# A change to a kernel

A Trainium2 kernel in Tile. Each change is traced through the code before it is run; then its result is given, and at the end why.

## The inputs

From the reference program:

~~~python
D_MODEL = 1024
BATCH = 1
SEQ = 256
DEPTH = 1
ATT_Q_HEADS = 8
ATT_KV_HEADS = 2
ATT_HEAD_DIM = 64
WINDOW = 128
ATT_BLOCK = 128
GLA_HEADS = 4
GLA_DK = 64
GLA_DV = 128
GLA_GATE_RANK = 16
GLA_GATE_NORMALIZER = 16.0
GLA_CHUNK = 64
N_EXPERTS = 32
TOP_K = 4
D_EXPERT = 1024
SWIGLU_LIMIT = 7.0
SWIGLU_ALPHA = 1.702
MOE_BLOCK = 128
NORM_EPS = 1e-6
ATT_WIDTH = ATT_Q_HEADS * ATT_HEAD_DIM
ATT_KV_WIDTH = ATT_KV_HEADS * ATT_HEAD_DIM
GLA_K_WIDTH = GLA_HEADS * GLA_DK
GLA_V_WIDTH = GLA_HEADS * GLA_DV
MIX_WIDTH = ATT_WIDTH + GLA_V_WIDTH
IN_SPLITS = (ATT_WIDTH, ATT_KV_WIDTH, ATT_KV_WIDTH, GLA_K_WIDTH, GLA_K_WIDTH, GLA_V_WIDTH, GLA_V_WIDTH, GLA_GATE_RANK)
IN_WIDTH = 2 * ATT_WIDTH + 2 * ATT_KV_WIDTH + 2 * GLA_K_WIDTH + 2 * GLA_V_WIDTH + GLA_GATE_RANK - ATT_WIDTH
D_FF = 2816
A_HEADS = 8
A_HEAD_DIM = 64
A_WIDTH = A_HEADS * A_HEAD_DIM
MOBA_BLOCK = 256
MOBA_TOPK = 3
Q_CHUNK = 64
G_GROUPS = 8
G_CHUNK = 128
G_WIDTH = 512
G_GROUP_DIM = G_WIDTH // G_GROUPS
def setup_inputs(seed=0):
    out = dict(first_inputs(seed))
    for name, value in second_inputs(seed + 1).items():
        if name != "x":
            out[name + "_2"] = value
    return out
def setup_inputs(seed=0):
    import zlib
    import numpy as np
    out = dict(_drawn_inputs(seed))
    spreads = {}
    factors = {'g_post_mix': 4.626,
     'g_post_ffn': 8.0,
     'g_gla_norm': 2.715,
     'sinks': 4.359,
     'b_router': 3.606,
     'b_mlp1': 7.807,
     'b_mlp2': 8.0,
     'ffn1_norm_2': 2.792,
     'mix_norm_2': 2.812,
     'gmlp_ln_g_2': 8.0,
     'gmlp_ln_b_2': 45.82,
     'gmlp_b_s_2': 3.798,
     'b_gate_2': 8.0,
     'ffn2_norm_2': 3.149}
    for name, (base, spread) in spreads.items():
        noise = np.random.default_rng([zlib.crc32(name.encode()), seed]).standard_normal(out[name].shape)
        drawn = base * np.exp(spread * noise) if base else spread * noise
        out[name] = __import__('jax').numpy.asarray(drawn.astype(out[name].dtype))
    for name, factor in factors.items():
        out[name] = (out[name] * factor).astype(out[name].dtype)
    return out
~~~

## The kernel

This version passes the check below. Parts that the changes do not touch are left out, as marked.

~~~python
from contextlib import ExitStack
import numpy as np
import concourse.bass as bass
import concourse.tile as tile
from concourse import mybir
from concourse.bass import ds
from concourse._compat import with_exitstack
F32 = mybir.dt.float32
F32R = mybir.dt.float32r
BF16 = mybir.dt.bfloat16
I32 = mybir.dt.int32
U32 = mybir.dt.uint32
AF = mybir.ActivationFunctionType
OP = mybir.AluOpType
# ... lines 15 to 40 left out
def body(ctx: ExitStack, tc: tile.TileContext, I, out, dbg=None, n_experts=NE):
# ... lines 42 to 46 left out
    const = ctx.enter_context(tc.tile_pool(name="const", bufs=1))
# ... lines 48 to 61 left out
    FC = S4.enter_context(tc.tile_pool(name="first", bufs=1, side="right"))
# ... lines 63 to 68 left out
    def wps(name):
        if len(banks) == 1:
            return banks["w"].tile([128, 512], F32, name=name, tag="w")
        tags = banks["tags"]
        tags.append(tags.pop(0))
        return banks["w"].tile([128, 512], F32, name=name, tag=tags[-1], bufs=1)
# ... lines 75 to 85 left out
    def load_more():
        while state["loaded"] < len(chunks) and slots:
            i = state["loaded"]
            s = slots.pop(0)
            if i >= s[2]:
                continue
# ... lines 92 to 97 left out
            for _ in range(small_at.get(i, 0)):
                if small:
                    nc.sync.dma_start(*small.pop(0))
    def raw(key):
        return tiles[where[key]]
    def done(key):
        slots.append(slot_of[where[key]])
        load_more()
# ... lines 106 to 116 left out
    def add_ada(i, k):
        add(("ada", i, k), (flat(2048), w_ada[k * 128:(k + 1) * 128, i * 2048:(i + 1) * 2048]))
# ... lines 119 to 204 left out
    ones = const.tile([128, 128], F32, name="ones")
# ... lines 206 to 208 left out
    nc.vector.memset(ones, 1.0)
    nc.vector.memset(avg, 1.0 / D)
    pat = [[1, 128]]
    nc.gpsimd.affine_select(ident, ones, pat, OP.is_equal, 0.0, base=0, channel_multiplier=-1)
    nc.gpsimd.affine_select(upper, ones, pat, OP.is_ge, 0.0, base=0, channel_multiplier=-1)
# ... lines 214 to 253 left out
    def split(pool, src, shape, name, tag, bufs, hi_view=None):
        hi = pool.tile(shape, F32R, name=name + "h", tag=tag + "h", bufs=bufs)
        lo = pool.tile(shape, F32R, name=name + "l", tag=tag + "l", bufs=bufs)
        nc.scalar.activation(hi, src, AF.Copy)
        nc.vector.tensor_tensor(lo, src, hi.bitcast(F32), op=OP.subtract)
        return hi, lo
    def mm3(ps, wl, xl, nk, first=True, k0=0):
        (wh, wo), (xh, xo) = wl, xl
        for k in range(nk):
            for a, b in ((wh(k), xh[:, k0 + k, :]), (wh(k), xo[:, k0 + k, :]), (wo(k), xh[:, k0 + k, :])):
                nc.tensor.matmul(ps, a, b, start=first, stop=False, skip_group_check=True)
                first = False
# ... lines 266 to 280 left out
    def rsqrt_of(pool, ss, n, scale):
# ... lines 282 to 284 left out
        nc.scalar.activation(y, ss, AF.Sqrt, scale=scale, bias=eps_t[:, 0:1])
        nc.vector.tensor_scalar(v, ss, scale, EPS, op0=OP.mult, op1=OP.add)
# ... lines 287 to 295 left out
    class Rstd:
# ... lines 297 to 299 left out
        def add(self, c, square):
# ... lines 301 to 303 left out
            nc.tensor.matmul(self.p[32 * g:32 * g + 32, :T], avg, square, start=(c < 4), stop=(c >= 4),
                             tile_position=(0, 32 * g), skip_group_check=True)
# ... lines 306 to 326 left out
        def rows_sb(self):
            rs = self.pool.tile([128, T], F32, name="rs", tag="rs", bufs=1)
            nc.scalar.activation(rs, self.rows(), AF.Copy)
            return rs
    def down3(banks, w, xh, xl, first):
        wh, wl = w
        for c in range(KD):
            o = banks[c // 2][:, (c % 2) * 256:(c % 2) * 256 + 256]
            cs = slice(c * 128, (c + 1) * 128)
            f = first and c % 2 == 0
# ... lines 337 to 342 left out
    class Units:
# ... lines 344 to 349 left out
        def high_to(self, n):
            while self.highs < min(n, len(self.items)):
# ... lines 352 to 356 left out
                else:
                    both = self.pool.tile([128, 2048], F32R, name="u", tag=f"{self.tag}{self.highs % self.bufs}", bufs=1)
                    hi, self.low_of[self.highs] = both[:, 0:1024], both[:, 1024:2048]
                nc.scalar.activation(hi if spec is None else spec(hi), view(raw(key)), AF.Copy)
                self.got[self.highs] = hi
                self.highs += 1
        def emit_to(self, n):
            while self.lows < min(n, len(self.items)):
# ... lines 365 to 372 left out
                nc.vector.tensor_tensor(vl, view(raw(key)), vh.bitcast(F32), op=OP.subtract)
                self.got[self.lows] = (hi, lo)
                self.lows += 1
                if last:
                    done(key)
        def get(self, i):
            self.high_to(i + 1 + self.ahead + self.high)
            self.emit_to(i + 1 + self.ahead)
            return self.got.pop(i)
# ... lines 382 to 404 left out
    class Normed:
# ... lines 406 to 410 left out
        def high(self, c0, c1, x=None):
            for c in range(c0, c1):
                nc.scalar.activation(self.hi[:, c, :], self.x[:, c, :] if x is None else x[:, c - c0, :], AF.Copy,
                                     scale=self.gain(c))
# ... lines 415 to 424 left out
    class Pipe:
        def __init__(self):
            self.steps = []
        def start(self, g):
            if next(g, self) is not self:
                self.steps.append(g)
        def tick(self):
            self.steps = [g for g in self.steps if next(g, self) is not self]
        def drain(self):
            while self.steps:
                self.tick()
    class Attention:
        def __init__(self, pool, bank, qT, kT, v, mask, scale, sink, hi, lo):
            self.pool, self.bank, self.qT, self.kT, self.v, self.mask = pool, bank, qT, kT, v, mask
            self.scale, self.sink, self.hi, self.lo = scale, sink, hi, lo
        def step(self, i):
# ... lines 441 to 458 left out
            if self.sink is None:
                nc.vector.scalar_tensor_tensor(nm, m, -1.0, self.scale[:, :, None].to_broadcast([128, 2, 2]),
# ... lines 461 to 465 left out
                nc.vector.tensor_scalar(nm, m, -1.0, None, op0=OP.mult)
            yield
            if self.sink is not None:
                nc.scalar.activation(es, es, AF.Exp)
            for h, b, sl in parts:
                nc.scalar.activation(S[:, h, sl], ps[h][:, sl], AF.Exp, bias=nm[:, b, h:h + 1],
                                     scale=0.125 if self.scale is None else self.scale[:, b:b + 1],
                                     accum_out=l[:, b, h:h + 1])
            yield
            if self.sink is not None:
                nc.vector.tensor_tensor(l, l, es, op=OP.add)
            nc.vector.reciprocal(rl, l)
            yield
            for h, b, sl in parts:
                nc.scalar.activation(S[:, h, sl], S[:, h, sl], AF.Copy, scale=rl[:, b, h:h + 1])
            yield
            PT = pool.tile([128, 2, 3, 128], F32, name="PT", tag="PT", bufs=1)
            for h in range(2):
                pt = wps("ptp")
                for s in range(3):
                    transpose(pt[:, s * 128:(s + 1) * 128], S[:, h, s * 128:(s + 1) * 128])
                nc.scalar.activation(PT[:, h], pt[:, :384].rearrange("p (s q) -> p s q", s=3), AF.Copy)
            yield
            po = self.bank("pvo")
            for b in range(2):
                for s in range(2):
                    o = po[64 * s:64 * s + 64, :]
                    v = self.v(i, s, b)
                    if b == 0:
                        nc.tensor.matmul(o[:, 0:256], v, PT[:, s, 0:2, :], start=True, stop=False, skip_group_check=True)
                    else:
                        nc.tensor.matmul(o[:, 128:256], v, PT[:, s, 2, :], start=False, stop=True,
                                         skip_group_check=True)
            yield
            nc.scalar.activation(self.hi[:, i, :], po[:, :T], AF.Copy)
            nc.vector.tensor_tensor(self.lo[:, i, :], po[:, :T], self.hi[:, i, :].bitcast(F32), op=OP.subtract)
    def gain_row(dst, i):
        for q in range(2):
            p = wps("gp")
            for c in range(4):
                nc.tensor.matmul(p[:, c * 128:(c + 1) * 128], gs[:, i, 4 * q + c:4 * q + c + 1].to_broadcast([128, 128]),
                                 ident, start=(c == 0), stop=(c == 3), skip_group_check=True)
            yield
            nc.scalar.activation(dst[q], p, AF.Copy)
    modT = const.tile([128, 48], F32, name="modT")
    vT = const.tile([128, 128], F32, name="vT")
    gs = const.tile([128, 4, 8], F32, name="gs")
    lbias = const.tile([128, NE], F32, name="lbias")
    xT = xpool.tile([128, KD, T], F32, name="xT", tag="xb")
    def whole(j):
        return lambda t: t.rearrange("p (k n) -> p k n", n=256)[:, :, j * 128:(j + 1) * 128]
    def k128(t):
        return t.rearrange("p (k n) -> p k n", n=128)
    def k264(t):
        return t.rearrange("p (k s n) -> p k s n", s=2, n=64)
    with ExitStack() as ph:
        P = ph.enter_context(tc.tile_pool(name="pre", bufs=1, side="right"))
        pipe = Pipe()
        mixh = P.tile([128, 8, T], F32R, name="mixh")
        mixl = P.tile([128, 8, T], F32R, name="mixl")
        S0 = ph.enter_context(ExitStack())
        h1h = h1.tile([128, KD, T], F32R, name="h1h")
        h1l = h1.tile([128, KD, T], F32R, name="h1l")
        sq = E.tile([128, KD, T], F32, name="sq")
        p = acc("cp")
        nc.tensor.transpose(p[:, 0:32], cvec, ident[0:32, 0:32])
        cT = P.tile([128, 8], F32, name="cT")
        nc.vector.tensor_copy(cT, p[:, 0:8])
        ce = P.tile([128, 8], F32, name="ce")
        nc.scalar.activation(ce, cT, AF.Sigmoid)
        cpad = P.tile([128, KD, 32], F32, name="cpad")
        nc.vector.memset(cpad, 0.0)
        nc.vector.tensor_tensor(cpad[:, :, 0], cT, ce, op=OP.mult)
        ps = [wps("xp") for _ in range(4)]
        for b in range(2):
            for c in range(KD):
                transpose(ps[c // 2][:, (c % 2) * 256 + b * 128:(c % 2) * 256 + b * 128 + 128],
                          x_tok[:, b, c * 128:(c + 1) * 128])
        for q in range(4):
            v = ps[q].rearrange("p (a t) -> p a t", a=2)
# ... lines 546 to 551 stand in the diff
            p = modp[i]
            for k in ks:
                w = raw(("ada", i, k))
                for g in range(4):
                    nc.tensor.matmul(p[32 * g:32 * g + 32, :], cpad[:, k, :], w[:, g * 512:(g + 1) * 512],
                                     start=(k == 0), stop=(k == KD - 1), tile_position=(0, 32 * g))
                done(("ada", i, k))
        def modulated(i):
            ms = P.tile([128, 512], F32, name="ms", tag="ms", bufs=1)
            nc.vector.tensor_copy(ms, modp.pop(i))
            yield
            pt = wps("modt")
            for b in range(4):
                transpose(pt[:, b * 128:(b + 1) * 128], ms[:, b * 128:(b + 1) * 128])
            yield
            r0 = row["b_ada"] + 16 * i
            nc.vector.tensor_tensor(modT[:, 16 * i:16 * i + 16].rearrange("p (g b) -> p b g", g=4),
                                    pt.rearrange("p (b g r) -> p b g r", b=4, g=4)[:, :, :, 0],
                                    vT[:, r0:r0 + 16].rearrange("p (g b) -> p b g", g=4), op=OP.add)
        U = Units(Y, 3, 2)
        def k264(t):
            return t.rearrange("p (k s n) -> p k s n", s=2, n=64)
        for j in range(2):
            for a in range(2):
                U.plan(("q", j), (lambda a: lambda t: t.rearrange("p (k s h n) -> p k s h n", s=2, h=2, n=64)[:, :, :, a, :])(a),
                       a == 1, k264)
        for j in (2, 4, 3, 5, 6, 7, 8):
            for a in range(2):
                U.plan(("in", j), whole(a), a == 1, k128)
        st = Rstd(E, acc)
        modulate(0, range(0, 2))
        for c in range(KD):
            st.add(c, sq[:, c, :])
        st.part_out()
        modulate(0, range(2, 3))
        st.tokens()
        modulate(0, range(3, 4))
        rs = st.rows()
        xn = sq
        for c in range(0, KD, 2):
            nc.vector.tensor_tensor(xn[:, c:c + 2, :], xT[:, c:c + 2, :], rs[:, None, :].to_broadcast([128, 2, T]),
                                    op=OP.mult)
        slots.append((xpool, "xb", state["moe_start"]))
        load_more()
        p = acc("vp")
        transpose(p[:, 0:128], vecs)
        nc.vector.tensor_copy(vT, p[:, 0:128])
        modulate(0, range(4, KD))
        U.high_to(2)
        pipe.start(modulated(0))
        pipe.drain()
        dump("mod0", modT[:, 0:16])
        nc.vector.scalar_tensor_tensor(gs[:, 0, :], modT[:, 8:16], 1.0, vT[:, 0:8], op0=OP.add, op1=OP.mult)
        ts = {}
        for c in range(KD + 1):
            if c < KD:
                t = ts[c] = E.tile([128, T], F32, name="nt", tag="nt", bufs=3)
                if c % 2:
                    nc.scalar.activation(t, xn[:, c, :], AF.Identity, scale=gs[:, 0, c:c + 1], bias=modT[:, c:c + 1])
                else:
                    nc.vector.tensor_scalar(t, xn[:, c, :], gs[:, 0, c:c + 1], modT[:, c:c + 1], op0=OP.mult, op1=OP.add)
                nc.scalar.activation(h1h[:, c, :], t, AF.Copy)
            if c in (1, 6):
                U.emit_to(c // 6 + 1)
            if c:
                nc.vector.tensor_tensor(h1l[:, c - 1, :], ts.pop(c - 1), h1h[:, c - 1, :].bitcast(F32), op=OP.subtract)
        S2.close()
        Z = S0.enter_context(tc.tile_pool(name="att", bufs=1, side="right"))
        qT = P.tile([128, 4, T], F32, name="qT", tag="qT")
        kT = P.tile([128, T], F32, name="kT", tag="kT")
        gqT = P.tile([128, 2, T], F32, name="gqT", tag="gqT")
        gkT = P.tile([128, 2, T], F32, name="gkT", tag="gkT")
        av = P.tile([128, 2, 128], F32, name="av", tag="av")
        gv = P.tile([128, 2, 512], F32, name="gv", tag="gv")
        sgT = P.tile([128, 4, T], F32, name="sgT", tag="sgT")
        sinks = sink_b.rearrange("p (s i) -> p i s", s=2)
        bps = wps
        A = Attention(Z, acc, qT, lambda i: kT, lambda i, s, b: av[:, b, 64 * s:64 * s + 64], mask1_b, None,
                      lambda i: sinks[:, i, :], mixh[:, 0:4, :], mixl[:, 0:4, :])
        def to_tok(src, dst):
# ... lines 632 to 636 left out
        def logit_shift():
            p = bps("lb")
            for k in range(KD):
                nc.tensor.matmul(p[:, 0:NE], modT[:, 24 + k:25 + k].to_broadcast([128, 128]), w_rt[:, k, :],
                                 start=(k == 0), stop=(k == KD - 1))
            yield
            nc.vector.tensor_tensor(lbias, p[:, 0:NE], rout_b, op=OP.add)
# ... lines 644 to 675 left out
        def gla_gate():
            pg = bps("gap")
            for k in range(0, KD, 4):
                for j, h in enumerate((h1h, h1l)):
                    for g in range(4):
                        nc.tensor.matmul(pg[32 * g:32 * g + 32, :T], w_ga[:, k + g, :],
                                         h[:, k + g, :].bitcast(F32),
                                         start=(k + j == 0), stop=(k + j == 5), tile_position=(0, 32 * g),
# ... lines 684 to 745 left out
        def gla_keys(j):
# ... lines 747 to 752 left out
            nc.scalar.activation(late["kdt"][:, :, j, :], pk[:, :256].rearrange("p (b c) -> p b c", b=2), AF.Copy)
# ... lines 754 to 760 left out
                                     gv[r, n // 2, j * 256:(j + 1) * 256], start=(j == 0), stop=False,
                                     skip_group_check=True)
                yield
                for s in range(2):
                    d = slice(64 * s, 64 * s + 64)
                    for j in range(2):
                        o = sts[d, n, j, s * 128:(s + 1) * 128]
                        pv = pkv[d, j * 256 + s * 128:j * 256 + (s + 1) * 128]
                        if n == 0:
                            nc.vector.tensor_copy(o, pv)
                        else:
                            nc.vector.scalar_tensor_tensor(o, sts[d, n - 1, j, s * 128:(s + 1) * 128],
                                                           dec[d, 4 * j + n:4 * j + n + 1], pv, op0=OP.mult, op1=OP.add)
        def gla_out():
            o_sb = late["o"] = P.tile([128, 2, 4, 128], F32, name="o_sb", tag="qT")
            for b in range(2):
                po = bps("po")
                for h in range(4):
                    nc.tensor.matmul(po[:, h * 128:(h + 1) * 128], AT[:, h, b, :], gv[:, b, h * 128:(h + 1) * 128],
                                     start=(h == 0), stop=False, skip_group_check=True)
                for j in range(2):
                    for c in range(2):
                        n = 2 * b + c
                        if n == 0:
                            continue
                        nc.tensor.matmul(po[64 * c:64 * c + 64, j * 256:(j + 1) * 256], qe[:, j, n * 64:(n + 1) * 64],
                                         sts[:, n - 1, j, :], start=False, stop=False, skip_group_check=True)
                yield
                nc.scalar.activation(o_sb[:, b], po.rearrange("p (h v) -> p h v", h=4), AF.Copy)
                scr = Z.tile([128, 4, 128], F32, name="scr", tag="gexp", bufs=2)
                nc.scalar.activation(scr, po.rearrange("p (h v) -> p h v", h=4), AF.Square, scale=128.0 ** -0.5)
                nc.vector.tensor_reduce(ss[:, b * 4:b * 4 + 4], scr, axis=AX.X, op=OP.add)
            nc.vector.tensor_scalar(ss, ss, EPS, None, op0=OP.add)
            r = rsqrt(Z, ss, 8, "gr")
            for h in range(4):
                for b in range(2):
                    nc.vector.scalar_tensor_tensor(o_sb[:, b, h, :], o_sb[:, b, h, :], r[:, b * 4 + h:b * 4 + h + 1],
                                                   glan_b, op0=OP.mult, op1=OP.mult)
                if h % 2 == 0:
                    yield
        def gla_end(h):
            pt = bps("ot")
            for b in range(2):
                transpose(pt[:, b * 128:(b + 1) * 128], late["o"][:, b, h, :])
            yield
            of = Z.tile([128, T], F32, name="of", tag=("ks", "kd", "qs", "bT")[h])
            nc.vector.scalar_tensor_tensor(of, pt[:, :T], 0.5, sgT[:, h, :], op0=OP.mult, op1=OP.mult)
            nc.scalar.activation(mixh[:, 4 + h, :], of, AF.Copy)
            yield
            nc.vector.tensor_tensor(mixl[:, 4 + h, :], of, mixh[:, 4 + h, :].bitcast(F32), op=OP.subtract)
        gs1 = []
        def gain_rows():
            nc.vector.tensor_tensor(gs[:, 1, :], modT[:, 16:24], vT[:, 8:16], op=OP.mult)
            yield
            gs1.extend(P.tile([128, 512], F32, name="gs1", tag=t) for t in ("gqT", "gkT"))
            yield from gain_row(gs1, 1)
        def gains():
            nc.vector.scalar_tensor_tensor(gs[:, 2, :], modT[:, 32:40], 1.0, vT[:, 16:24], op0=OP.add, op1=OP.mult)
            nc.vector.tensor_tensor(gs[:, 3, :], modT[:, 40:48], vT[:, 24:32], op=OP.mult)
            nc.vector.tensor_tensor(w_rt, w_rt, gs[:, 2, :][:, :, None].to_broadcast([128, KD, NE]), op=OP.mult)
            yield
        def both(*steps):
            for g in steps:
                yield from g
        start = {
            0: [first_biases],
            1: [gla_gate],
            5: [lambda: A.step(0)],
            7: [lambda: A.step(1)],
            9: [lambda: A.step(2), gla_scale],
            11: [lambda: A.step(3)],
            12: [lambda: gla_keys(0)],
            13: [lambda: gla_keys(1), lambda: gla_scores(0)],
            14: [lambda: gla_scores(1)],
            15: [lambda: gla_scores(2), gla_states],
            16: [lambda: gla_scores(3)],
            17: [gla_out],
        }
        modulations = {3: 1, 5: 2, 7: 2, 9: 2, 11: 2, 13: 2, 15: 2, 17: 3}
        left = [(i, k) for i in (1, 2) for k in range(KD)]
# ... lines 841 to 849 stand in the diff
            mm3(ps[:, :T], pair(w), (h1h, h1l), KD)
            pipe.tick()
            z = ps[:, :T]
            if u < 4:
                nc.scalar.activation(qT[:, u, :], z, AF.Copy)
            elif u == 4:
                nc.scalar.activation(kT, z, AF.Copy)
            elif u == 5 or 10 <= u < 14:
                tmp = Y.tile([128, T], F32, name="vtmp", tag="vtmp", bufs=2)
                nc.scalar.activation(tmp, z, AF.Copy)
                pipe.start(later(to_tok(tmp, av if u == 5 else gv[:, :, (u - 10) * 128:(u - 9) * 128])))
            elif u < 8:
                nc.scalar.activation(gkT[:, u - 6, :], z, AF.Copy)
            elif u < 10:
                nc.scalar.activation(gqT[:, u - 8, :], z, AF.Copy, scale=0.125)
            else:
                i = u - 14
                nc.scalar.activation(sgT[:, i, :], z, AF.Tanh, scale=0.5)
                nc.vector.scalar_tensor_tensor(sgT[:, i, :], sgT[:, i, :], 1.0, z, op0=OP.add, op1=OP.mult)
            for g in start.get(u, ()):
                pipe.start(g())
            modulate_some(modulations.get(u, 0))
        S1.close()
        more_slots(rst, "ringb", NB, state["moe_end"])
        Y = rst.enter_context(tc.tile_pool(name="ringc", bufs=1))
        U = Units(Y, NC, 1, tag="ringc")
        for j in range(4):
            rows2(U, ("out", j))
        pipe.tick()
        parts = ((0, 0), (1, 0), (0, 1), (1, 1))
        y_ps = [acc("y") for _ in parts]
        def out_k(k, w, n):
            b, h = parts[n]
            t, cs = slice(b * 128, (b + 1) * 128), slice(h * 512, (h + 1) * 512)
            for i, (x, v) in enumerate(((mixh, w[0]), (mixl, w[0]), (mixh, w[1]))):
                nc.tensor.matmul(y_ps[n], x[:, k, t], v[:, cs], start=(k + i == 0), stop=(k + i == 9),
                                 skip_group_check=True)
        for k in range(6):
            if k == 4:
                pipe.drain()
                S0.close()
                more_slots(rst, "ringd", ND, state["moe_end"])
                dump("mixT", mixh.bitcast(F32))
                load_table(AF.Sqrt)
            w = U.get(k)
            for n in range(4):
                out_k(k, w, n)
            pipe.tick()
# ... lines 898 to 904 stand in the diff
            sq = P.tile([128, 512], F32, name="sq1", tag="ms", bufs=1)
            nc.scalar.activation(sq, x, AF.Square, accum_out=ssum[:, i, h, b:b + 1])
        def gained(n):
            nc.vector.tensor_tensor(ys[n], y_ps[n], gs1[parts[n][1]], op=OP.mult)
        for n, (b, h) in enumerate(parts):
            for k in (6, 7):
                out_k(k, w[k - 6], n)
            squares(0, y_ps[n], n)
            if n == 3:
                r = token_rstd(P, 0)
            else:
                gained(n)
        slots.extend((Y, f"ringc{i}", state["moe_end"]) for i in range(NC))
        load_more()
        for n, (b, h) in enumerate(parts):
            xv = x_tok[:, b, h * 512:(h + 1) * 512]
            if n == 2:
                gained(3)
            nc.vector.scalar_tensor_tensor(xv, ys[n], r[:, b:b + 1], xv, op0=OP.mult, op1=OP.add)
            squares(1, xv, n)
    S4.close()
    def vcol(name):
        return lambda c: vT[:, row[name] + c:row[name] + c + 1]
    order = {}
    seq1, seq2 = [], []
    def plan_block():
        def reg(name):
            order[name] = len(U.items)
        def plan_ffn(n, seq):
            for f in range(NF):
                seq.append(("gu", f))
                if f == 2:
                    seq.append(("d", 0))
                if f > 1 and (n == 1 or f < NF - 2):
                    seq.append(("d", f - 1))
            seq.extend(("d", f) for f in range(NF - 1 if n == 1 else NF - 3, NF))
            for kind, f in seq:
                p, a = divmod(f, 2)
                if kind == "gu":
                    for s in ("g", "u"):
                        reg((s, n, f))
                        U.plan((s, n, p), whole(a), a == 1, k128)
                else:
                    reg(("d", n, f))
                    U.plan(("d", n, p), (lambda a: lambda t: t[:, a * 1024:(a + 1) * 1024])(a), a == 1)
        plan_ffn(1, seq1)
        for s, js in (("in2", IN2), ("gate", range(8))):
            for j in js:
                for a in range(2):
                    reg((s, j, a))
                    U.plan((s, j), whole(a), a == 1, k128)
        for j in range(2):
            for a in range(2):
                for s in ("ba", "bg"):
                    reg((s, j, a))
                    U.plan((s, j), (lambda a: lambda t: t.rearrange("p (k n) -> p k n", n=512)[:, :, a * 256:(a + 1) * 256])(a),
                           a == 1, lambda t: t.rearrange("p (k n) -> p k n", n=256))
        for j in range(4):
            for a in range(2):
                reg(("out2", j, a))
                U.plan(("out2", j), whole(a), a == 1, k128)
        plan_ffn(2, seq2)
    def swiglu(F, n, xn, seq, down, each=None, y=None):
        sp = {}
        gups = {}
        st = Stats(B, acc) if y is None else Rstd(B, acc, y)
        known = 1 if y is None else 2
        rs = None
        def act(f, halves=((0, 2),)):
            gu = F.tile([128, 2, T], F32, name="gu", tag="gu", bufs=2)
            s = F.tile([128, T], F32, name="fs", tag="fs", bufs=2)
            for a0, a1 in halves:
                p = gups[f][a0][:, a0 * T:a1 * T].rearrange("p (a t) -> p a t", t=T)
                nc.vector.tensor_tensor(gu[:, a0:a1, :], p,
                                        rs[:, None, :].to_broadcast([128, a1 - a0, T]), op=OP.mult)
                if a0 == 0:
                    nc.scalar.activation(s, gu[:, 0, :], AF.Sigmoid)
                    nc.vector.tensor_tensor(s, gu[:, 0, :], s, op=OP.mult)
                if a1 == 1:
                    yield
# ... lines 985 to 987 left out
        for kind, f in seq:
            if kind == "gu":
                last = f == NF - 1
                gups[f] = [acc("gu") if y is not None and f < 2 else wps("gu")] * 2
                if last:
                    gups[f] = gups[f][0], wps("gu")
                mm3(gups[f][0][:, 0:T], pair(U.get(order[("g", n, f)])), xn.pair, KD)
# ... lines 995 to 1005 left out
                mm3(gups[f][1][:, T:2 * T], pair(U.get(order[("u", n, f)])), xn.pair, KD, first=last)
# ... lines 1007 to 1014 left out
    def ffn1(x, xn, x_out, gain, y):
        dps = []
        def down(f, sp):
            if not dps:
                dps.extend(acc("dn") for _ in range(4))
            down3(dps, U.get(order[("d", 1, f)]), *sp, f == 0)
# ... lines 1021 to 1032 left out
    with ExitStack() as ph:
# ... lines 1034 to 1046 left out
        def gather_rows(sel, w, between=None):
            ps = []
            for q in range(2):
                p = wps("xrp")
                if q == 0:
# ... lines 1052 to 1059 left out
                    first = p
                else:
                    for n, pn in ((0, p), (1, first)):
# ... lines 1063 to 1067 left out
                    ps += [p, first]
            return ps
        def gather_out(ps, w):
            xr = []
            for q in range(2):
                xr.append(P.tile([128, 512], F32, name="xr", tag="yl" if q else "yh", bufs=1))
                nc.scalar.activation(xr[q][0:w, :], ps[1 + q][0:w, :], AF.Copy, scale=ps[0][0:w, :])
            return ps[1:], xr
        def gather_half(ps, q, w, xgs):
# ... lines 1077 to 1079 left out
            for i, xg in enumerate(xgs):
                for c in range(4):
                    k = 4 * q + c
                    at = p[:, c * w + i * CAP:c * w + (i + 1) * CAP]
                    if c < 2:
                        nc.scalar.activation(xg[:, k, :], at, AF.Identity, scale=gs[:, 2, k:k + 1],
                                             bias=modT[:, 24 + k:25 + k])
                    elif c == 2:
# ... lines 1088 to 1093 left out
        def gather_few(sel, w, xg):
# ... lines 1095 to 1099 left out
            p = wps("xrp")
            for b in range(2):
                for x in (x_hi, x_lo):
                    for g in range(n):
                        nc.tensor.matmul(p[w * g:w * g + w, 0:m], ys[:, b], x[:, b, g * m:(g + 1) * m].bitcast(F32),
                                         start=(b == 0 and x is x_hi), stop=(b == 1 and x is x_lo),
                                         skip_group_check=True, tile_position=(0, w * g))
            xr = P.tile([128, 512], F32, name="xr", tag="yh", bufs=1)
            nc.scalar.activation(xr[:, 0:m], p[:, 0:m], AF.Copy)
            m //= 128
            qs = [p, wps("xrt")]
# ... lines 1111 to 1113 left out
            for c in range(m):
# ... lines 1115 to 1120 left out
                else:
                    for g in range(n):
                        k = m * g + c
                        nc.scalar.activation(xg[:, k, :], at[:, g], AF.Identity, scale=gs[:, 2, k:k + 1],
# ... lines 1125 to 1135 left out
        nc.gpsimd.affine_select(strict, ones, pat, OP.is_gt, 0.0, base=0, channel_multiplier=-1)
# ... lines 1137 to 1144 left out
        pl = wps("pl")
        for h in range(2):
# ... lines 1147 to 1150 left out
            nc.scalar.activation(x1[:, 4 * h:4 * h + 2, :], pts[2 * h].rearrange("p (a t) -> p a t", a=2), AF.Copy)
# ... lines 1152 to 1154 left out
        for c in range(KD):
            g = c % 4
            nc.tensor.matmul(pl[32 * g:32 * g + 32, :T], w_rt[:, c, :], x1[:, c, :], start=(c < 4), stop=(c >= 4),
                             tile_position=(0, 32 * g), skip_group_check=True)
        lpart = P.tile([128, T], F32, name="lpart", tag="og")
        nc.scalar.activation(lpart, pl[:, :T], AF.Copy)
        pl = wps("pl2")
# ... lines 1162 to 1166 left out
        for p in o_ps:
            nc.tensor.matmul(p, oh3[96:128, 0:1].to_broadcast([32, 128]), b13[96:128, 0:512], start=True, stop=False,
                             skip_group_check=True, tile_position=(96, 0))
# ... lines 1170 to 1172 left out
        def up_start(us, w, e):
            for u, i, c in blocks(us, w):
                nc.tensor.matmul(u, oh3[:, e:e + 1].to_broadcast([128, w]), b13[:, i * 512:(i + 1) * 512], start=True,
                                 stop=False, skip_group_check=True, tile_position=(0, c))
# ... lines 1177 to 1182 left out
        for h in range(2):
            for b in range(2):
                cs = slice(h * 512, (h + 1) * 512)
                nc.scalar.activation(x_hi[:, b, cs], x_tok[:, b, cs], AF.Copy)
# ... lines 1187 to 1203 left out
        for b in range(2):
            with nc.allow_low_precision(reason="zeros and ones"):
                nc.vector.tensor_reduce(M[:, b, :], oh[:, b].rearrange("p k e -> p e k"), axis=AX.X, op=OP.add)
        pp = wps("pp")
# ... lines 1208 to 1250 left out
        def slots_of(e, sel, w, pm):
            for b in range(2):
                for c in range(128 // w):
                    nc.tensor.matmul(pm[w * c:w * c + w, 0:2], sel[:, b, :].bitcast(F32), gt2[:, b, e, :],
                                     start=(b == 0), stop=(b == 1), skip_group_check=True, tile_position=(0, w * c))
# ... lines 1256 to 1258 left out
        def glu(us, a_sb, rs=(0,)):
            for r in rs:
# ... lines 1261 to 1266 left out
                nc.scalar.activation(s, g, AF.Sigmoid, scale=1.702)
# ... lines 1268 to 1270 left out
        def turn(a_sb, rs, aT, pt):
            for r in rs:
                for h in range(2):
                    transpose(pt[:, (2 * r + h) * 128:(2 * r + h + 1) * 128], a_sb[:, r, h * 128:(h + 1) * 128])
                nc.scalar.activation(aT[:, r * 256:(r + 1) * 256], pt[:, r * 256:(r + 1) * 256], AF.Copy)
        def down_q(yp, w, wt, q, aT, part=None):
# ... lines 1277 to 1279 left out
            for h in range(2):
                a = aT[:, (2 * r + h) * 128 + c * w:(2 * r + h) * 128 + (c + 1) * w]
                for d in range(n):
                    o = h * D + d * m
                    if part is not None:
                        if o // 512 != part:
                            continue
                        o %= 512
                    nc.tensor.matmul(yp[w * d:w * d + w, 0:m], a, wt[:, o:o + m],
                                     start=(q + h == 0), stop=(q + h == 4), skip_group_check=True,
                                     tile_position=(0, w * d))
        def rows_out(yp, w, tg):
# ... lines 1292 to 1294 left out
            nc.scalar.activation(yh, yp[:, 0:m], AF.Copy, scale=tg[:, 1:2])
# ... lines 1296 to 1300 left out
        def spread(rows, w, sg, by_bank=False):
            n = 128 // w
            for g in range(n // 2):
# ... lines 1304 to 1308 left out
                for y, b, dh in steps:
                    p = slice(w * dh, w * dh + w)
                    nc.tensor.matmul(o_part(b, dh, n), sg[p, b * 128:(b + 1) * 128], y[p, :], start=False,
                                     stop=False, skip_group_check=True, tile_position=(w * dh, 0))
# ... lines 1313 to 1317 left out
        def next_slots(e, q, done):
            nc.vector.tensor_scalar(q[:, :, e:e + 1], q[:, :, e:e + 1], -float(done), None, op0=OP.add)
            sel = select(lambda b: q[:, b, e:e + 1][:, :, None], 1, MORE, "selx", 1)[:, :, 0]
            pm = wps("pm")
# ... lines 1322 to 1324 left out
        def further(e, ax):
# ... lines 1326 to 1335 left out
            us = [wps("v")]
            up_start(us, MORE, e)
            for k in range(KD):
                for u, i, c in blocks(us, MORE):
                    nc.tensor.matmul(u, xgx[:, k, :], load(("m1", e, k), i), start=False, stop=(k == KD - 1),
                                     skip_group_check=True, tile_position=(0, c))
            glu(us, ax)
            aTx = P.tile([128, 256], F32, name="aTx", tag="s", bufs=1)
            turn(ax, (0,), aTx, wps("apt"))
            yp = wps("yp")
# ... lines 1346 to 1359 left out
        for e in range(n_experts):
# ... lines 1361 to 1366 left out
            def up(i, ks, us=us, xg=xg, e=e, j=j):
                for k in ks:
                    for u, n, c in blocks(us, CAP)[2 * i:2 * i + 2]:
                        nc.tensor.matmul(u, xg[j][:, k, :], raw(("m1", e, k))[:, n * 512:(n + 1) * 512],
                                         start=False, stop=(k == KD - 1), skip_group_check=True, tile_position=(0, c))
# ... lines 1372 to 1378 left out
            def up_more(ks, e=e):
                vs = [wps("v")]
                if 0 in ks:
                    up_start(vs, MORE, e)
                for k in ks:
                    for u, n, c in blocks(vs, MORE):
                        nc.tensor.matmul(u, xgx[:, k, :], raw(("m1", e, k))[:, n * 512:(n + 1) * 512], start=(k == 4),
                                         stop=(k % 4 == 3), skip_group_check=True, tile_position=(0, c))
                return vs[0]
            vx = P.tile([128, 512], F32, name="vx", tag="aT", bufs=1)
            with tc.If(more > 0):
                next_slots(e, q1, CAP)
                nc.scalar.activation(vx, up_more(range(4)), AF.Copy)
            done(("m1", e, 0))
            for k in range(1, 4):
                up(0, (k,))
                up(1, (k,))
                done(("m1", e, k))
# ... lines 1397 to 1409 left out
            if e == n_experts - 1:
                for k in range(4, KD):
                    up(0, (k,))
                    up(1, (k,))
                    done(("m1", e, k))
# ... lines 1415 to 1418 left out
            else:
# ... lines 1420 to 1425 left out
                for k in range(4, KD):
                    up(1, (k,))
                    done(("m1", e, k))
            if e == min(BIAS_AT, n_experts - 1):
# ... lines 1430 to 1432 left out
                pt = wps("gtp")
                for b in range(2):
                    transpose(pt[:, b * 128:(b + 1) * 128], gd[:, b].rearrange("p g e -> p (g e)"))
                nc.scalar.activation(gT, pt[:, :T], AF.Copy)
                dump("gT", gT[0:32, :])
                for g in range(2):
                    if g:
                        between()
                    for b in range(2):
                        for q in (g, g + 2):
                            r = slice(32 * q, 32 * q + 32)
                            nc.tensor.matmul(o_part(b, q, 4), gT[r, b * 128:(b + 1) * 128], b2[r, :], start=False,
                                             stop=False, skip_group_check=True, tile_position=(32 * q, 0))
# ... lines 1446 to 1450 left out
            pt = wps("apt")
# ... lines 1452 to 1457 left out
            with tc.If(more > 0):
                aTx = P.tile([128, 256], F32, name="aTx", tag="s", bufs=1)
                turn(ax, (0,), aTx, wps("apt"))
                yx = wps("yp")
                for q in range(4):
                    down_q(yx, MORE, raw(("m2", e, q)), q, aTx)
            banks["tags"] = tags
            yp = wps("yp")
            for q in range(4):
                down_q(yp, CAP, raw(("m2", e, q)), q, aT)
                done(("m2", e, q))
# ... lines 1469 to 1491 left out
        pts = [wps("x2t").rearrange("p (a t) -> p a t", a=2) for _ in range(4)]
# ... lines 1493 to 1521 left out
        for q in range(4):
# ... lines 1523 to 1525 left out
            else:
                nc.scalar.activation(x, pts[q], AF.Copy)
# ... lines 1528 to 1543 left out
    pipe = Pipe()
    with ExitStack() as mx:
# ... lines 1546 to 1570 left out
        def turned(src, dst, scale=None):
            for a in range(2):
# ... lines 1573 to 1577 left out
                if scale is None:
                    nc.scalar.activation(d, pt[:, :256].rearrange("p (b c) -> p b c", b=2), AF.Copy)
                else:
                    for b in range(2):
                        nc.scalar.activation(d[:, b, :], pt[:, b * 128:(b + 1) * 128], AF.Copy, scale=scale[:, b:b + 1])
        def gelu2(ps, rs, dst, j):
# ... lines 1584 to 1589 left out
            nc.scalar.activation(t, t, AF.Tanh, scale=0.7978845608028654 * 0.044715)
# ... lines 1591 to 1596 left out
        def values2(ps, dst):
            d = W3.tile([128, 2, T], F32, name="vt2", tag="vt2", bufs=1)
            nc.scalar.activation(d, ps, AF.Copy)
            yield
            yield from turned(d, dst, st.r.y)
        def spatial_weights(ws, wT):
            for q in range(2):
# ... lines 1604 to 1606 left out
                nc.scalar.activation(wT[:, q * 4:q * 4 + 4, :], pt.rearrange("p (g i) -> p g i", g=4), AF.Copy)
# ... lines 1608 to 1626 left out
        def spatial(i):
# ... lines 1628 to 1640 left out
            nc.scalar.activation(gmh[:, i, :], t, AF.Copy)
# ... lines 1642 to 1646 left out
        for n, j in enumerate(IN2):
            ps = wps("z2")
            for a in range(2):
                mm3(ps[:, a * T:(a + 1) * T], pair(U.get(order[("in2", j, a)])), xn.pair, KD, first=(a == 0))
                pipe.tick()
# ... lines 1652 to 1655 left out
                elif 2 * n + a == 1:
# ... lines 1657 to 1659 left out
                elif 2 * n + a == 2:
# ... lines 1661 to 1665 left out
            while rs is not None and held:
                k, z = held.pop(0)
                i = 2 * (k % 2)
                if k < 2:
                    nc.scalar.activation(q2[:, i:i + 2, :], z, AF.Copy)
                elif k < 4:
                    nc.vector.tensor_tensor(k2[:, i:i + 2, :], z, rs[:, None, :].to_broadcast([128, 2, T]), op=OP.mult)
                elif k < 6:
                    pipe.start(values2(z, v2[:, :, i * 128:(i + 2) * 128]))
                else:
                    pipe.start(gelu2(z, rs, None if k < 8 else vg[:, :, i * 128:(i + 2) * 128], i))
            if n == 4:
                pipe.start(spatial_weights(ws, wT))
            if n == NORM_AT:
                pipe.start(layer_norm())
        A = Attention(W3, acc, q2, lambda i: k2[:, i, :], lambda i, s, b: v2[:, b, 128 * i + 64 * s:128 * i + 64 * s + 64],
                      mask2_b, y8, None, ath, atl)
        for j in range(8):
            ps = wps("gt")
            for a in range(2):
                mm3(ps[:, a * T:(a + 1) * T], pair(U.get(order[("gate", j, a)])), xn.pair, KD, first=(a == 0))
                pipe.tick()
                c = 2 * j + a
                if c < 4:
                    pipe.start(spatial(c))
                if c in (2, 5, 8, 11):
                    pipe.start(A.step(c // 3))
# ... lines 1693 to 1695 left out
            for a in range(2):
                nc.scalar.activation(g[:, a, :], g[:, a, :], AF.Tanh, scale=0.5, bias=hb[:, 2 * j + a:2 * j + a + 1])
        pipe.drain()
# ... lines 1699 to 1705 left out
        def merged(c, ps):
# ... lines 1707 to 1710 left out
            nc.scalar.activation(mgh[:, c, :], g[:, 0, :], AF.Copy)
            yield
            nc.vector.tensor_tensor(mgl[:, c, :], g[:, 0, :], mgh[:, c, :].bitcast(F32), op=OP.subtract)
        for j in range(2):
            for a in range(2):
                ua, ug = (U.get(order[(s, j, a)]) for s in ("ba", "bg"))
                for o in range(2):
                    ps = wps("br")
                    mm3(ps[:, 0:T], pair(ua, 256, o * 128), (ath, atl), 4)
                    mm3(ps[:, T:2 * T], pair(ug, 256, o * 128), (gmh, gml), 4, first=False)
                    pipe.tick()
                    pipe.start(merged(j * 4 + a * 2 + o, ps))
        pipe.drain()
        x4 = xpool.tile([128, KD, T], F32, name="x4", tag="xb")
        xn = Normed(B, x4, vcol("ffn2_norm_2"))
        for j in range(4):
            for a in range(2):
                c = 2 * j + a
                ps = wps("o2")
                mm3(ps[:, :T], pair(U.get(order[("out2", j, a)])), (mgh, mgl), KD)
# ... lines 1731 to 1742 left out
    def turn_x4(f):
# ... lines 1744 to 1748 left out
        elif f < 5:
            b, h, cs = part(f - 1)
            pt = wps("x4t")
            for c in range(4):
                transpose(pt[:, c * 128:(c + 1) * 128], x4[:, 4 * h + c, b * 128:(b + 1) * 128])
            nc.scalar.activation(x5[:, b, cs], pt, AF.Copy)
        elif f == NF - 1:
# ... lines 1756 to 1762 left out
    def down2(f, sp):
        if f == 0:
            dps.extend(acc("dn") for _ in parts)
        w = U.get(order[("d", 2, f)])
# ... lines 1767 to 1774 left out
    def sums(n):
# ... lines 1776 to 1783 left out
    def mean_square(b):
        s5, v, y, a = (F.tile([128, 1], F32, name=f"s5{i}", tag=f"s5{i}", bufs=2) for i in range(4))
        nc.vector.tensor_tensor(s5, ssum[:, 0, 0, b:b + 1], ssum[:, 0, 1, b:b + 1], op=OP.add)
        nc.scalar.activation(y, s5, AF.Sqrt, scale=1.0 / D, bias=eps_t[:, 0:1])
# ... lines 1788 to 1798 left out
    def scaled(n, r, queue):
# ... lines 1800 to 1803 left out
        elif n == 1:
            nc.vector.tensor_scalar(o, o, r, None, op0=OP.mult)
        else:
            nc.scalar.activation(o, o, AF.Copy, scale=r)
        queue.dma_start(out[0, b * 128:(b + 1) * 128, cs], o)
    for n, i in ((0, 0), (1, 0), (0, 1), (1, 1), (2, 0), (2, 1), (3, 0), (3, 1)):
        down_part(n, *held[i])
        if i:
            sums(n)
            if n == 2:
                first = mean_square(0)
            if n < 3:
                gained(n)
    r = factor(*first)
# ... lines 1818 to 1844 left out
~~~

## The check

Each version is built for the chip and then run in the instruction-level simulator with its race detector on. The run must end, and the outputs must be finite and agree with the reference within bounds. A version can fail by a data race, a semaphore race, a deadlock, NaN or inf, wrong values, a read of memory that it has not written, or a refusal by the build. The simulator fills memory that was never written with NaN and refuses most reads of bytes that still belong to an earlier tile. Tile gives a tile its slot at its first write; tiles of one tag take their slots in the order in which the code first writes them, while other ready work may be reordered; a deadlock over slots is found when the kernel is built.

## Change 1, to the kernel above

~~~diff
--- before.py
+++ after.py
@@ -546,6 +546,28 @@
             nc.vector.tensor_copy(xT[:, 2 * q:2 * q + 2, :], v)
             nc.scalar.activation(sq[:, 2 * q:2 * q + 2, :], v, AF.Square)
         modp = {}
+        sums = {}
+        def modulate_rows(i, k):
+            t = raw(("ada", i, k))
+            if k < 2:
+                first = sums.get(i)
+                sums[i] = t
+            if k == 0:
+                nc.scalar.activation(t, t, AF.Copy, scale=cpad[:, 0, 0:1])
+            elif k == 1:
+                nc.scalar.activation(t, t, AF.Copy, scale=cpad[:, k, 0:1])
+                nc.gpsimd.tensor_tensor(sums[i], t, first, op=OP.add)
+                done(("ada", i, 0))
+            else:
+                nc.scalar.activation(t, t, AF.Copy, scale=cpad[:, k, 0:1])
+                nc.gpsimd.tensor_tensor(sums[i], sums[i], t, op=OP.add)
+                done(("ada", i, k))
+        def modulate_sums(i):
+            modp[i] = wps("modp")
+            for g in range(4):
+                nc.tensor.matmul(modp[i][32 * g:32 * g + 32, :], ones[:, 0:32], sums[i][:, g * 512:(g + 1) * 512],
+                                 start=True, stop=True, tile_position=(0, 32 * g))
+            done(("ada", i, 1))
         def modulate(i, ks):
             if 0 in ks:
                 modp[i] = acc("modp")
@@ -841,9 +863,12 @@
         def modulate_some(n):
             for _ in range(n):
                 i, k = left.pop(0)
+                if i == 2:
+                    modulate_rows(i, k)
+                    continue
                 modulate(i, (k,))
                 if k == KD - 1:
-                    pipe.start(both(modulated(1), logit_shift(), gain_rows()) if i == 1 else both(modulated(2), gains()))
+                    pipe.start(both(modulated(1), logit_shift(), gain_rows()))
         for u in range(18):
             ps = wps("proj")
             w = U.get(u)
@@ -898,7 +923,11 @@
             if k == 2:
                 for h in range(4):
                     pipe.start(gla_end(h))
+            if k == 4:
+                modulate_sums(2)
+                pipe.start(both(modulated(2), gains()))
         w = U.get(6), U.get(7)
+        pipe.drain()
         ys = [t[:, i, :] for t in (P.tile([128, 2, 512], F32, name="ys", tag=n) for n in ("gv", "qT")) for i in range(2)]
         def squares(i, x, n):
             b, h = parts[n]
~~~

### Trace

1. The diff, in order.
 - Hunk 1 adds the dict `sums`. It adds `modulate_rows(i, k)`, which scales a ring tile in place on ScalarE and adds on GpSimd. It adds `modulate_sums(i)`, with four matmuls into a `wps("modp")` bank and a late `done(("ada", i, 1))`.
 - Hunk 2 sends the i == 2 rows in `modulate_some` to `modulate_rows` and drops the start of `both(modulated(2), gains())` there.
 - Hunk 3 calls `modulate_sums(2)` and starts that pipe after the tick of k == 4 in the output loop. It adds `pipe.drain()` after `w = U.get(6), U.get(7)`.

2. Trips of `left`. `modulations` gives 1+2+2+2+2+2+2+3 = 16, which equals the 16 pairs.
 - u=3 takes (1,0); u=5 takes (1,1),(1,2); u=7 takes (1,3),(1,4); u=9 takes (1,5),(1,6).
 - u=11 takes (1,7),(2,0); u=13 takes (2,1),(2,2); u=15 takes (2,3),(2,4); u=17 takes (2,5),(2,6),(2,7).
 - `if k == KD - 1` is now reached only by i == 1, so the shortened `pipe.start` is right. All eight rows of i == 2 are taken before the output loop.

3. `modulate_rows` by hand.
 - k=0: `first` is None, `sums[2]` = t0, and t0 is scaled by `cpad[:, 0, 0:1]`. No `done`.
 - k=1: `first` = t0, `sums[2]` = t1, and t1 is scaled. GpSimd writes t1 = t1 + t0, then `done` of chunk 0 follows.
 - k=4: `sums[2]` is still t1. t4 is scaled and added, then `done` of chunk 4.
 - k=7: the same. `first` is unbound for k >= 2 but is not read there.
 The eight products are each added once, and t1 keeps its slot. The release of each other slot comes after the add that reads it in program order, and Tile makes a release depend on all accessors, so a refill cannot overtake the add.

4. Are the operands legal? `nc.scalar.activation(t, t, AF.Copy, scale=cpad[:, k, 0:1])` takes a [128,1] fp32 scale, the form already used with `rl[:, b, h:h + 1]`. The GpSimd add has three fp32 SBUF operands of [128, 2048] and touches no PSUM. In place, output and input are the same addresses, element by element. Each GpSimd core serves its own 16 partitions in every one of these adds, so the stale cross-core read of which the Trainium skill warns in "GPSIMD Engine Reference" has no place here. The ScalarE-to-GpSimd edges are tile dependencies that Tile orders.

5. Who writes `cpad`? `memset(cpad, 0.0)`, then `cpad[:, :, 0]` = cT * ce, both before the projection loop. It lies in P, which stays open through the output loop. Closed.

6. Is the arithmetic the same? The old form gave row 32g = sum over k and p of cpad[p,k,0] * w[p, g*512+n]. The new form puts sum over k of c*w in t1, then `ones[:, 0:32]` sums the partitions. All 32 rows of a quadrant now hold the value, where rows 1 to 31 were zero. Does anything read those rows? `modulated` transposes ms and takes `[:, :, :, 0]` of "p (b g r)" with g=4, so r = 32 entries per group and only r = 0 is read. Values agree up to fp32 rounding order. The matmul is fp32 by fp32 as before, and `ones` comes from `memset(ones, 1.0)` in the const pool.

7. PSUM write. Output `modp[i][32g:32g+32, :]` is [32, 512] fp32, one bank of 2 KiB. Each g has start=True and stop=True, in its own quadrant at tile position (0, 32g). By "PSUM — Partial Sum Buffer" in the Trainium skill, `first_mm` clears only the quadrants written, so the four do not disturb each other. All share row tile 0, so the row-tile collision does not apply.

8. Does `wps("modp")` take a bank still needed? The `gla_end` generators start after k=2's tick, one `bps("ot")` each, and read it on k=3's tick. They are drained at the head of k=4 by `pipe.drain()`. No generator holds a work bank when `modulate_sums` comes. `pipe.start` at once runs `tensor_copy(ms, modp.pop(i))`, the last read of the bank. The tick of k=5 takes `wps("modt")` and transposes; the added drain does the read into modT. No wait cycle arises from two such tiles. The `acc` banks lose one allocation, while y_ps has its own four. The definition of `acc` is left out, but removing a tile held over many steps adds no wait.

9. Tag "ms", bufs=1. The ms of modulated(2) is written after k=4 and last read by the transposes at k=5's tick. `squares` writes `sq1` under tag "ms" after the added drain. The earlier ms of modulated(1) started at u=11 and is read long before. The order of first writes matches the order of releases. Closed.

10. Consumers of the late results. `logit_shift` reads `modT[:, 24 + k]`, columns 24 to 31, written by modulated(1), and reads the unscaled `w_rt`. It is in the pipe started at u=11, drained at k=4's head, before `gains` scales `w_rt`. `gain_rows` reads modT 16:24. Modulated(2) writes 32:48, read by `gains` in the same generator after it. Outside `gains`, `gs[:, 2, :]` and the scaled `w_rt` are printed as read only after `S4.close()`. With two yields in modulated(2) and one in gains, everything ends in the drain before `ys`. That drain matters: no later drain of this pipe is printed. Closed.

11. Name check. A later `def sums(n)` in `body` rebinds the same closure name. The dict is used only up to k=4 of the output loop, while the def stands near the end of `body` and runs afterwards. There is no unbound or wrong object at any call.

12. Slot holding. Chunk (2,0) now waits from u=11 to u=13, and (2,1) from u=13 to after k=4. The ring has one slot fewer, two between u=11 and u=13. Can a `raw(key)` come before its load in program order, or a small DMA keyed by `small_at` slip past its reader? The ring count and chunk order are left out. What is printed: `slots.append((xpool, "xb", ...))` adds a slot, and `more_slots(rst, "ringb", NB, ...)` adds NB more after `S1.close()`, before the output units. Loads run ahead of use, so a lag of one chunk is plausible to absorb, but this stays unproved.

13. Could the held slot make a cycle? The refill DMA of slot (2,1) waits for the four matmuls, which wait on the adds, which wait on loads issued earlier. The chunks of ada 2 are all read before u=17 ends. `done(("ada", i, 1))` stands after the matmuls. If the slot is past its limit, `if i >= s[2]: continue` drops it. If it is "xb", later `xb` tiles are written after the release. No cycle follows from the printed lines.

14. Weighing. Arithmetic, engine legality, bank use and order of consumers all close. The riskiest new access is the matmul read of `sums[2]` at k=4, long after its load. It is closed by `done(("ada", i, 1))` standing after it, so the slot cannot be refilled before. What remains is the lookahead of the ring in unseen lines, which could show as an unloaded or unwritten tile. The forecast is a pass.

Verdict before the run: it passes the check (chance of passing: 81 in 100).

### Result

The version passed the check.

## Why change 1 passed

A near version read memory that it had not written, or went out of bounds:

~~~text
RuntimeError: Attempt to read data for sbuf tensor gs_191 (id: 48) accessed memory that's uninitialized
~~~

From that version to this one:

~~~diff
--- before.py
+++ after.py
@@ -928,4 +928,5 @@
                 pipe.start(both(modulated(2), gains()))
         w = U.get(6), U.get(7)
+        pipe.drain()
         ys = [t[:, i, :] for t in (P.tile([128, 2, 512], F32, name="ys", tag=n) for n in ("gv", "qT")) for i in range(2)]
         def squares(i, x, n):
~~~

The change moves the start of `both(modulated(2), gains())` to after the tick of k == 4 in the output loop. `pipe.start` runs it to its first yield, `tensor_copy(ms, modp.pop(i))`. The tick of k == 5 runs the transposes to the second yield. The loop is then over. Still pending are the write of `modT[:, 32:48]`, both `gs` writes of `gains` (`gs[:, 2, :]` and `gs[:, 3, :]`) and the scaling of `w_rt`.

`pipe.drain()` after `w = U.get(6), U.get(7)` emits them: its first tick runs all of these up to the yield in `gains`, and its second ends the generator. No later tick of this pipe is printed, and a fresh `pipe = Pipe()` follows in the second half.

The near version lacks only that line, so Python never traces those instructions. Its message, an uninitialized read of `gs_191`, fits. The reader is likely a use of `gs[:, 2, k:k + 1]` as a scale in the expert part, since the message names no instruction. In the kernel before the change the generator started at u=17. The tick before the output loop ran its transposes, the tick of k == 0 ran the `modT` write and `gains` up to its yield, and the tick of k == 1 ended it. The deciding rule comes from the printed `Pipe` code: a generator's instructions exist only once it is advanced. The message confirms it.

The trace in hindsight. The forecast was right. Step 10 decided it: it counts "two yields in modulated(2) and one in gains" and says "That drain matters: no later drain of this pipe is printed". The near run bears that out.

Step 12 is false in "two between u=11 and u=13". Only chunk (2,0) is held beyond its old release there. `done(("ada", i, 0))` comes in the k=1 call at u=13, when chunk (2,1) takes over as the one extra slot held.

Step 10 is also off in "drained at k=4's head" for the pipe started at u=11. By the printed yields, its six yields are used up by the start and the ticks of u=12 to u=16, and the tick of u=17 ends it. The order that the step needs, `logit_shift` before `gains`, holds all the same.

Step 12 left the ring's lookahead open on left-out lines. The pass settles it for the build and the simulator. Step 8 leaned on the left-out definition of `acc`, and the pass settles that likewise. A run on a chip: not run.

To carry over. When a change starts a generator-driven stage later in a loop, count its yields against the ticks and drains that remain, and check that its last writes are emitted before the pipe is abandoned and its results are read.
